# A change to a kernel

A Trainium2 kernel in raw Bass. Each change is traced through the code before it is run; then its result is given, and at the end why.

## The inputs

From the reference program:

~~~python
D_MODEL = 1024
BATCH = 1
SEQ = 256
DEPTH = 2
CHUNK = 64
Q_BLOCK = 128
N_MIXERS = 2
ATTN_HEADS = 8
ATTN_HEAD_DIM = 64
ATTN_WIDTH = ATTN_HEADS * 2 * ATTN_HEAD_DIM
ROPE_DIM = ATTN_HEAD_DIM // 4
ROPE_THETA = 500000.0
CONV_WIDTH = 3
CONV_CH = D_MODEL
D_FF = -(-8 * D_MODEL // (3 * 256)) * 256
ALPHA = (2 * DEPTH) ** 0.25
BETA = (8 * DEPTH) ** -0.25
N_ATTN_LAYERS = (DEPTH + 1) // 2
N_CONV_LAYERS = DEPTH // 2
LN_EPS = 1e-5
NEG_INF = -1e30
DEPTH_2 = 1
MIX_WIDTH = D_MODEL
N_MLSTM_HEADS = 4
MLSTM_HEAD_DIM = 128
MLSTM_WIDTH = N_MLSTM_HEADS * MLSTM_HEAD_DIM
N_SB_HEADS = 8
SB_HEAD_DIM = 64
SB_WIDTH = N_SB_HEADS * SB_HEAD_DIM
CONV_WIDTH_2 = 4
MLSTM_CHUNK = 128
SB_BLOCK = 128
PROJ_WIDTH = 4 * MLSTM_WIDTH + 2 * N_MLSTM_HEADS + 3 * SB_WIDTH
PROJ_SPLITS = (2 * MLSTM_WIDTH, 3 * MLSTM_WIDTH, 4 * MLSTM_WIDTH,
               4 * MLSTM_WIDTH + N_MLSTM_HEADS, 4 * MLSTM_WIDTH + 2 * N_MLSTM_HEADS)
MEM_TOKENS = 256
N_XATTN_HEADS = 4
PEER_HEADS = 8
def setup_inputs(seed=0):
    out = dict(first_inputs(seed))
    for name, value in second_inputs(seed + 1).items():
        if name != "x":
            out[name + "_2"] = value
    return out
def setup_inputs(seed=0):
    import zlib
    import numpy as np
    out = dict(_drawn_inputs(seed))
    spreads = {}
    factors = {'attn_lambda_q1': 4.624,
     'attn_lambda_k1': 3.393,
     'attn_lambda_q2': 8.0,
     'attn_subln_g': 5.514,
     'mix_norm_g_2': 2.765,
     'conv_b_2': 6.991,
     'igate_b_2': 64.0,
     'mlstm_norm_g_2': 5.313,
     'sb_norm_g_2': 5.862,
     'xattn_norm_g_2': 8.0,
     'mem_norm_g_2': 8.0,
     'ffn_norm_g_2': 53.854,
     'final_norm_g_2': 8.069}
    for name, (base, spread) in spreads.items():
        noise = np.random.default_rng([zlib.crc32(name.encode()), seed]).standard_normal(out[name].shape)
        drawn = base * np.exp(spread * noise) if base else spread * noise
        out[name] = __import__('jax').numpy.asarray(drawn.astype(out[name].dtype))
    for name, factor in factors.items():
        out[name] = (out[name] * factor).astype(out[name].dtype)
    return out
~~~

## The kernel

This version passes the check below. Parts that the changes do not touch are left out, as marked.

~~~python
import itertools
import numpy as np
import concourse.bass as bass
from concourse import mybir
from concourse.alu_op_type import AluOpType as ALU
F32 = mybir.dt.float32
BF16 = mybir.dt.bfloat16
F32R = mybir.dt.float32r
U32 = mybir.dt.uint32
ACT = mybir.ActivationFunctionType
AX = mybir.AxisListType.X
P = 128
D = 1024
KT = D // P
S = 256
FT = 22
CW = 2048
NR = 3
NS = 3
# ... lines 20 to 22 left out
US = 3
# ... lines 24 to 124 left out
def build(nc, a, out, ctx):
    def sem(name):
        return ctx.enter_context(nc.semaphore(name))
    at = [BASE]
    def sb(name, shape, dt=F32, off=None):
        size = int(np.prod(shape[1:])) * (2 if dt == BF16 else 4)
        size = -(-size // 32) * 32
        if off is None:
            off = at[0]
            at[0] += size
        else:
            o = off[0]
            off[0] += size
            assert off[0] <= nc.sbuf_usable_end, (name, off[0], nc.sbuf_usable_end)
            off = o
        return nc.alloc_sbuf_tensor_at(name, list(shape), dt, offset=off)
# ... lines 141 to 148 stand in the diff
    eps = sb("eps", [P, 2])
    lamv = sb("lamv", [P, 8])
    OX = at[0]
    raw += [sb("raw2", [P, CW])]
    wH = [sb(f"wH{i}", [P, CW], F32R) for i in range(NS)]
    wL = [sb(f"wL{i}", [P, CW], F32R) for i in range(NS)]
# ... lines 155 to 160 left out
    xk = sb("xk", [P, KT, S], off=o)
# ... lines 162 to 164 left out
    oH = sb("oH", [P, KT, S], F32R, off=[OW])
    oL = sb("oL", [P, KT, S], F32R, off=[OW + 8192])
# ... lines 167 to 169 left out
    KTt = sb("KT", [P, 8, S], off=o)
    V = sb("V", [P, 2, D], off=o)
    lq = sb("lq", [P, 4, 64], off=o)
    lpr = sb("lpr", [P, 2, 64], off=o)
    sub = sb("sub", [P, P], off=o)
    Sm = [sb(f"Sm{i}", [P, 2, S], off=o) for i in range(2)]
    AT = [sb(f"AT{i}", [P, 2, P], off=o) for i in range(2)]
# ... lines 177 to 182 stand in the diff
    rot = sb("rot", [P, 4, 64], off=o)
    o = [OW]
    fH = sb("fH", [P, FT, S], F32R, off=o)
    fL = sb("fL", [P, FT, S], F32R, off=o)
# ... lines 187 to 192 stand in the diff
    cw = sb("cw", [P, KT, 3], off=o)
    o = [OW]
    ct = sb("ct", [P, 8, 5], off=o)
    gwt = sb("gwt", [P, KT, 8], off=o)
    gwH = sb("gwH", [P, KT, 2, 32], F32R, off=[OV])
    gwL = sb("gwL", [P, KT, 2, 32], F32R, off=[OV + 2048])
# ... lines 199 to 279 left out
    half = [slice(0, 512), slice(512, D)]
# ... lines 281 to 285 left out
    def flat2(x):
        return x.rearrange("p a b -> p (a b)")
    s_raw = [sem(f"s_raw{i}") for i in range(NR)]
    s_gn = [sem(f"s_gn{i}") for i in range(NG)]
    s_u = [sem(f"s_u{i}") for i in range(UR)]
# ... lines 291 to 316 stand in the diff
    def low(n):
        return s_log if POOL_LOW[n] else s_lov
    def expert_low(n):
        if n == 0:
# ... lines 321 to 326 left out
    def row_done(r, name, k):
        if k < 3:
            return s_row, 3 * r + k + 1
        return s_used, max(n for n, (w, i) in enumerate(STREAM) if w == name) + 1
    def tensor(e):
        def weights(n, p):
            if p < PARTS[n]:
                e.wait_ge(low(n), LO[n] + p + 1)
        def turned(use, k):
            if use is not None and k % 4 == 0:
                e.wait_ge(s_tl, 4 * use + 3 + k // 4)
        def first_cols(n, bank, H, L, use):
            wh, wl = wH[n % NS], wL[n % NS]
            o = ps[bank][:, 0:S]
            e.wait_ge(s_tl, 4 * use + 1)
            for q in range(2):
                weights(n, q)
                e.wait_ge(s_th, 4 * use + 3 + q)
# ... lines 345 to 348 left out
                e.wait_ge(s_tl, 4 * use + 3 + q)
                for k in range(4 * q, 4 * q + 4):
                    w0 = k * 256
                    e.matmul(o, wh[:, w0:w0 + P], L[:, k, :], start=False, stop=k == KT - 1)
# ... lines 353 to 355 left out
        def cols(n, bank, off, wcol, H, L, fresh=True):
            wh, wl = wH[n % NS], wL[n % NS]
            o = ps[bank][:, off:off + S]
            for k in range(KT):
                w0 = k * 256 + wcol
                if fresh and k % 4 == 0:
                    weights(n, k // 4)
                e.matmul(o, wh[:, w0:w0 + P], H[:, k, :], start=k == 0, stop=False)
                e.matmul(o, wh[:, w0:w0 + P], L[:, k, :], start=False, stop=False)
                t = e.matmul(o, wl[:, w0:w0 + P], H[:, k, :], start=False, stop=k == KT - 1)
            return t
        def pair_cols(n, bank, H, L, use=None):
            if use is None:
                cols(n, bank, 0, 0, H, L)
            else:
# ... lines 371 to 376 stand in the diff
                for kk in range(4):
                    k = 4 * c + kk
                    if kk % 2 == 0:
                        weights(n + c, kk // 2)
                    if use is not None and k % 4 == 0:
                        e.wait_ge(s_tl, 4 * use + 3 + k // 4)
                    for t in range(2):
                        ts = slice(t * P, t * P + P)
                        if k == 0 and free[t] is not None:
                            e.wait_ge(free[t][0], free[t][1])
                        for m, (l, w) in enumerate(((xH, wh), (xH, wl), (xL, wh))):
                            r = e.matmul(ps[bank + t][:, :], l[:, k, ts], w[:, kk * 512:kk * 512 + 512],
                                         start=k == 0 and m == 0, stop=k == KT - 1 and m == 2)
                        if k == KT - 1 and t == 0:
                            r.then_inc(s_blk, 1)
                        if kk == 3 and t == 1:
                            r.then_inc(s_used, 1)
# ... lines 394 to 397 left out
        def rows(n, order, H, L, ready, free, tail=1, late=None):
            order = list(order)
            body = len(order) - tail
            def last_piece(i, t):
                wh, wl = wH[(n + i) % NS], wL[(n + i) % NS]
# ... lines 403 to 418 left out
            def piece(i, t, kk, begin):
                c, wh, wl = order[i], wH[(n + i) % NS], wL[(n + i) % NS]
# ... lines 421 to 434 left out
            for i in range(body):
# ... lines 436 to 441 left out
                piece(i, 1, 1, False).then_inc(s_used, 1)
                yield
            for t in range(2):
                for i in range(body, len(order)):
# ... lines 446 to 450 left out
                    if t == 1:
                        r.then_inc(s_used, 1)
                if t == 0:
                    yield
        def whole(g):
            for _ in g:
                pass
# ... lines 458 to 466 left out
        def memory(i, bank, use=None):
# ... lines 468 to 472 left out
            wh, wl = wH[n % NS], wL[n % NS]
# ... lines 474 to 488 left out
        def first_block():
            wh, wl = wH[0], wL[0]
# ... lines 491 to 537 left out
        def att_scores(u):
            hd, j = UNITS[u]
            nk = P * (j + 1)
            if u % 8 < 2:
                e.wait_ge(s_qkT, 2 * TURNED[1, hd // 4] + j + 1)
            if u:
                e.wait_ge(s_sm, u)
# ... lines 545 to 548 left out
        def att_turn(u):
            hd, j = UNITS[u]
            b, i = 6 + u % 2, u % 2
            e.wait_ge(s_Am, u + 1)
            if u < 2:
                e.wait_ge(s_qkT, 2 * TURNED[1, 0] + u + 1)
            elif u >= 6 and u % 4 == 2:
                e.wait_ge(s_oL, u // 4)
            else:
                e.wait_ge(s_Os, u - 1)
# ... lines 559 to 561 left out
        def att_out(u):
            hd, j = UNITS[u]
            b, i = 6 + u % 2, u % 2
            e.wait_ge(s_AT, u + 1)
            if u % 8 < 2:
                e.wait_ge(s_keep, 2 * KEPT[4 + hd // 4] + j + 1)
# ... lines 568 to 570 left out
        def att_join(g):
            b = 6
            e.wait_ge(s_on, g + 1)
            e.wait_ge(s_Os, 4 * g + 5 if g < 3 else 15)
# ... lines 575 to 577 left out
        def att_fill():
# ... lines 579 to 594 left out
            for i in range(M[0]):
                if i < 2:
                    e.wait_ge(s_qkT, 7 + i)
                else:
                    e.wait_ge(s_mem, i - 1)
                yield from memory(i, i % 2, T_MEM if i == 0 else None)
                yield
            yield from rows(first("wo"), range(4), oH, oL, (s_oH, s_oL, [c + 1 for c in range(4)]),
                            ((s_mem, 3), (s_mem, 2), (s_keep, 11), (s_keep, 12)))
# ... lines 604 to 615 left out
        whole(fill)
        def turn_cols(n, bank, use, nat, ready, more=(), free=0):
            for m, i in enumerate(more):
                e.wait_ge(s_add, free + m)
                whole(memory(i, m))
            turn(use, nat, ready)
            whole(pair_cols(n, bank, xH, xL, use))
        def swiglu(layer, ln, use, more, r):
# ... lines 624 to 632 stand in the diff
        n0 = first("cin")
        turn_cols(n0, 4, T_CIN, h, lambda j, q: (s_ln, 4 * LN_F0 + 2 * j + q + 1), range(M[1], M[2]), 4 * LN_F0 + 1)
        for c in range(1, 8):
            if c >= 4:
                e.wait_ge(s_up, c - 3)
            whole(pair_cols(n0 + c, 4 + c % 4, xH, xL))
        for c in range(4):
            for q in range(2):
                n = 2 * c + q
                if n < 4:
                    e.wait_ge(s_up, n + 5)
                else:
                    e.wait_ge(s_zv, n - 3)
                r = cols(n0 + 8 + c, 4 + n % 4, 0, q * P, xH, xL, q == 0)
                if q == 0:
                    r.then_inc(s_zc, 1)
                else:
                    r.then_inc(s_used, 1)
        whole(rows(first("cout"), range(4), fH, fL, (s_zH, s_zL, [2 * c + 2 for c in range(4)]),
                   ((s_mem, 5), (s_add, 4 * LN_F0 + 2), (s_add, 4 * LN_F0 + 3), (s_add, 4 * LN_F0 + 4)), 2))
# ... lines 653 to 656 left out
        e.wait_ge(s_mem, 7)
# ... lines 658 to 666 left out
        def st_logits(g):
            e.wait_ge(s_sq, 2 * g + 2)
            if g == 0:
                e.wait_ge(s_gv, GV_F)
                e.wait_ge(s_mem, 8)
                e.wait_ge(s_add, 4 * LN_F1 + 4)
# ... lines 673 to 707 left out
        def gates_turn():
            e.wait_ge(s_sq, 2)
            e.wait_ge(s_gv, GV_MAX)
# ... lines 711 to 851 left out
        def sub_scores(j, q):
            n = first("sk")
            wh, wl = wH[n % NS], wL[n % NS]
# ... lines 855 to 877 left out
        def expert_in(i):
            b, wh, wl = 4 + i % 2, uH[i % US], uL[i % US]
# ... lines 880 to 908 left out
        def expert_out(i):
            wh, wl = uH[(P + i) % US], uL[(P + i) % US]
# ... lines 911 to 922 left out
        def last_out(b):
            ts, qs_ = slice(b // 2 * P, b // 2 * P + P), slice(b % 2 * 512, b % 2 * 512 + 512)
            for i in range(P - LAST, P):
                wh, wl = uH[(P + i) % US], uL[(P + i) % US]
# ... lines 927 to 937 left out
    def scalar(e):
# ... lines 939 to 965 left out
        def whole(g):
            for _ in g:
                pass
# ... lines 969 to 1058 left out
        def att_scores(u):
            hd, j = UNITS[u]
            i, nk = u % 2, P * (j + 1)
            e.wait_ge(s_mx, u + 1)
            for c in range(2):
                r = e.activation(Sm[i][:, c, 0:nk], Sm[i][:, c, 0:nk], ACT.Exp, bias=sm[i][:, c:c + 1], accum_out=sm[i][:, 2 + c:3 + c])
            r.then_inc(s_ex, 1)
        def att_turn(u):
# ... lines 1067 to 1069 left out
            e.activation(flat2(AT[i][:, 0:j + 1, :]), ps[b][:, 0:P * (j + 1)], ACT.Copy).then_inc(s_AT, 1)
        def att_out(u):
# ... lines 1072 to 1074 left out
            e.activation(junk[:, 0:P], ps[b][:, S:S + P], ACT.Square, accum_out=ss[g][:, 0, n:n + 1]).then_inc(s_Os, 1)
        def att_norm(g):
            e.wait_ge(s_Os, 4 * g + 4)
            root(ss[g % 2][:, 1, :], ss[g % 2][:, 0, :], 1.0 / P, 0, s_atr)
        def att_join(g):
            e.wait_ge(s_ojn, g + 1)
            e.activation(oH[:, 2 * g:2 * g + 2, :], halves(ps[6]), ACT.Copy).then_inc(s_oH, 1)
# ... lines 1082 to 1122 left out
        whole(fill)
# ... lines 1124 to 1130 left out
                then()
            split(n + NS)
            for m, i in enumerate(more):
                memory(i, m)
# ... lines 1135 to 1141 stand in the diff
                    split(n0 + f + NS)
# ... lines 1143 to 1149 stand in the diff
            whole(take_rows(first(f"dn{layer}"), FT // 2, 2))
        swiglu(0, T_GU0, range(M[0], M[1]))
        cin = first("cin")
        layer_norm(LN_F0, 0)
        split(first("dn0") + FT // 2 + 2)
        layer_norm(LN_F0, 1)
        for c in range(8):
            b, i = 4 + c % 4, c % 2
            if c == 0:
                turn_cols(cin, T_CIN, xH, range(M[1], M[2]))
            else:
                split(cin + c + NS)
            e.wait_ge(s_used, cin + c + 1)
            if c >= 2:
                e.wait_ge(s_up, c - 1)
            e.activation(sg[i][:, :], ps[b][:, 0:S], ACT.Copy).then_inc(s_cg, 1)
        for n in range(8):
            if n % 2 == 0:
                split(cin + 8 + n // 2 + NS)
            e.wait_ge(s_zv, n + 1)
            e.activation(fH[:, n, :], fv[n % 2][:, :], ACT.Copy).then_inc(s_zH, 1)
# ... lines 1171 to 1181 left out
        def st_heads(w, c, bank):
            e.wait_ge(s_used, mixer(2 * w + c) + 1)
            e.activation(flat2((qs, ks)[w][:, 2 * c:2 * c + 2, :]), ps[bank], ACT.Copy, scale=0.125 if w == 0 else 1.0).then_inc(s_sq, 1)
        def keep_block(dst, bank, blk, n, fn, sig):
            for j in range(2):
                if j == 0:
                    e.wait_ge(s_blk, blk)
                else:
                    e.wait_ge(s_used, n + 2)
                e.activation(dst[:, j, :], ps[bank + j], fn).then_inc(sig, 1)
        def st_logits(g):
# ... lines 1193 to 1195 left out
            e.activation(zs[:, :, :], banks[:, 0:4, 0:384], ACT.Copy).then_inc(s_lz, 1)
            e.wait_ge(s_zm, g + 1)
            e.activation(ze[g][:, :, :], ze[g][:, :, :], ACT.Exp, scale=-1.0).then_inc(s_ac, 1)
            t = next(own)
            e.wait_ge(s_ac, t)
# ... lines 1201 to 1204 left out
        def st_out(g):
            e.wait_ge(s_sto, g + 1)
            e.activation(sO[:, :, :], ps[ST_BANK[g]].rearrange("p (j d) -> p j d", j=2), ACT.Copy).then_inc(s_ac, 1)
            t = next(own)
            e.wait_ge(s_ac, t)
# ... lines 1210 to 1212 left out
        def join(c, bank):
            e.wait_ge(s_ejn, JOINED[c])
            e.activation(eH[:, 2 * c:2 * c + 2, :], halves(ps[bank]), ACT.Copy).then_inc(s_eH, 1)
        def ml_conv(c, b):
            i = c % 2
            e.wait_ge(s_used, mixer(8 + c) + 1)
            if c >= 2:
# ... lines 1220 to 1226 stand in the diff
        def ml_scores(u):
            hd, j = MUNITS[u]
            i, nk = u % 2, P * (j + 1)
            e.wait_ge(s_wt, u + 1)
            e.activation(Wt[i][:, 0:nk], Wt[i][:, 0:nk], ACT.Exp, bias=gc[:, j, 0, hd:hd + 1]).then_inc(s_we, 1)
        def ml_turn(u):
            j, i, b = u % 2, u % 2, 4 + u % 4
            e.wait_ge(s_mlp, u + 1)
            e.activation(flat2(PT[i][:, 0:j + 1, :]), ps[b][:, 0:P * (j + 1)], ACT.Copy).then_inc(s_PT, 1)
# ... lines 1236 to 1238 left out
            if u:
                e.wait_ge(s_msq, u)
            e.activation(junk[:, 0:P], mO[g][:, n, :], ACT.Square, accum_out=s8[2 + g][:, 0, n:n + 1]).then_inc(s_msq, 1)
        def ml_norm(g):
# ... lines 1243 to 1249 stand in the diff
        st_heads(0, 0, 4)
        split(win + 1 + NS)
        e.wait_ge(s_gv, GV_ABS)
        e.activation(g1[:, :], g1[:, :], ACT.Exp, scale=-1.0).then_inc(s_ac, 1)
        t = next(own)
        e.wait_ge(s_ac, t)
# ... lines 1256 to 1258 left out
        e.wait_ge(s_gv, GV_SUM)
# ... lines 1260 to 1283 left out
        for c in range(4):
            e.wait_ge(s_cvq, c + 1)
            e.activation(qm[:, 2 * c:2 * c + 2, :], qm[:, 2 * c:2 * c + 2, :], ACT.Silu).then_inc(s_si, 1)
# ... lines 1287 to 1317 left out
        def x_query(c):
            e.wait_ge(s_used, xq0 + c + 1)
            e.activation(flat2(xq[:, 2 * c:2 * c + 2, :]), ps[c], ACT.Copy, scale=1.0 / 16).then_inc(s_xq, 1)
# ... lines 1321 to 1443 left out
    def vector(e):
        own = itertools.count(1)
        split_at = [0]
        def split(upto):
            while split_at[0] < min(upto, NCH):
# ... lines 1449 to 1452 left out
                for p in range(PARTS[n]):
                    c = part_cols(n, p)
                    e.wait_ge(s_hi, HI[n] + p + 1)
                    e.tensor_tensor(wL[n % NS][:, c], raw[n % NR][:, c], wH[n % NS][:, c].bitcast(F32), ALU.subtract).then_inc(s_lov, 1)
# ... lines 1457 to 1471 left out
        def whole(g):
            for _ in g:
                pass
        def turn(use, H, L, between=None):
            for j in range(2):
                if j == 1 and between is not None:
                    between()
                for q in range(2):
                    e.wait_ge(s_th, 4 * use + 2 * j + q + 1)
                    src = ps[4 + 2 * j + q].rearrange("p (k t) -> p k t", k=4)
                    d = slice(4 * q, 4 * q + 4), slice(j * P, j * P + P)
                    e.tensor_tensor(L[:, d[0], d[1]], src, H[:, d[0], d[1]].bitcast(F32), ALU.subtract).then_inc(s_tl, 1)
# ... lines 1484 to 1487 left out
        def rms(use, src, j, dst, name):
            e.wait_ge(s_rmr, 2 * use + j + 1)
            g = gain(name)
            for q in range(2):
                c = slice(512 * q, 512 * q + 512)
                e.scalar_tensor_tensor(dst[:, j, c], src[:, j, c], rs[:, j, 3:4], g[:, c], ALU.mult, ALU.mult).then_inc(s_nrm, 1)
        def ln_add(ln, r, name, j):
            for q in range(2):
# ... lines 1496 to 1498 left out
                e.scalar_tensor_tensor(hv, hv, ALPHA, ps[2 * j + q], ALU.mult, ALU.add, accum_out=mv[:, j, q:q + 1]).then_inc(s_add, 1)
            e.wait_ge(s_add, 4 * ln + 2 * j + 2)
            e.tensor_scalar(mv[:, j, 2:3], mv[:, j, 0:1], mv[:, j, 1:2], -1.0 / D, ALU.add, ALU.mult).then_inc(s_mean, 1)
        def ln_scale(ln, j, dst, g):
            gw = gain(g)
            e.wait_ge(s_mean, 2 * ln + j + 1)
            e.scalar_tensor_tensor(dst, h[:, j, :], mv[:, j, 2:3], gw[:, :], ALU.add, ALU.mult).then_inc(s_dv, 1)
            return next(own)
        def ln_shift(ln, j, src, scaled, b):
            bw = gain(b)
            e.wait_ge(s_lnr, 2 * ln + j + 1)
            e.wait_ge(s_dv, scaled)
            for q in range(2):
                e.scalar_tensor_tensor(h[:, j, half[q]], src[:, half[q]], rs[:, j, 1:2], bw[:, half[q]], ALU.mult, ALU.add).then_inc(s_ln, 1)
        e.memset(junk[:, 0:512], 0.0)
        e.memset(eps[:, 0:1], 1e-5)
        e.memset(eps[:, 1:2], 1e-6).then_inc(s_eps, 1)
        def first_part(p):
            c = part_cols(0, p)
            e.wait_ge(s_hi, HI[0] + p + 1)
            e.tensor_tensor(wL[0][:, c], raw[0][:, c], wH[0][:, c].bitcast(F32), ALU.subtract).then_inc(s_lov, 1)
        turn(T_X, xH, xL, lambda: first_part(0))
        first_part(1)
        split_at[0] = 1
        def rope(w, q):
            for j in range(2):
# ... lines 1525 to 1528 left out
                e.wait_ge(s_keep, 2 * KEPT[2 * w + q] + j + 1)
                e.wait_ge(s_cst, 16)
                if 2 * TURNED[w, q] + j:
                    e.wait_ge(s_rope, 2 * TURNED[w, q] + j)
                for n, name in enumerate(("cos", "sin")):
                    c = const(name)[:, j * P:j * P + 64].rearrange("p (g d) -> p g d", d=8)
                    e.tensor_tensor(r[n], both, c.unsqueeze(2).broadcast_to([P, 8, 2, 8]), ALU.mult).then_inc(s_dv, 1)
                    t = next(own)
                e.wait_ge(s_dv, t)
# ... lines 1538 to 1544 stand in the diff
        e.reduce_sum(lamv[:, 0:2], lpr[:, :, :], AX).then_inc(s_lams, 1)
        e.wait_ge(s_lame, 1)
        e.tensor_tensor(lamv[:, 4:5], lamv[:, 3:4], lamv[:, 2:3], ALU.subtract).then_inc(s_dv, 1)
        t = next(own)
# ... lines 1549 to 1555 stand in the diff
            rms(RM_MEM, nat, j, nat2, "mem")
        whole(take_blocks(2))
        rope(0, 0)
        turn(T_MEM, mH, mL)
        v0 = take_blocks(4)
# ... lines 1561 to 1563 left out
        def att_scores(u):
# ... lines 1565 to 1567 left out
            mk = const("amask")[:, j * S:j * S + nk].unsqueeze(1).broadcast_to([P, 2, nk])
            e.wait_ge(s_sco, u + 1)
            e.tensor_tensor(sv, banks[:, 4:6, 0:nk], mk, ALU.add).then_inc(s_sm, 1)
            e.wait_ge(s_sm, u + 1)
            e.tensor_reduce(m[:, 0:2], sv, AX, ALU.max, negate=True).then_inc(s_mx, 1)
            e.wait_ge(s_ex, u + 1)
# ... lines 1574 to 1576 left out
            e.tensor_scalar(m[:, 6:7], m[:, 5:6], lamv[:, 5:6], None, ALU.mult).then_inc(s_dv, 1)
            next(own)
            e.tensor_scalar(Sm[i][:, 0, 0:nk], Sm[i][:, 0, 0:nk], m[:, 4:5], None, ALU.mult).then_inc(s_dv, 1)
# ... lines 1580 to 1583 left out
            e.scalar_tensor_tensor(Am[i][:, 0:nk], Sm[i][:, 1, 0:nk], m[:, 6:7], Sm[i][:, 0, 0:nk], ALU.mult, ALU.add).then_inc(s_Am, 1)
        def att_norm(g):
            s = ss[g % 2]
            e.wait_ge(s_atr, g + 1)
# ... lines 1588 to 1590 left out
            r.then_inc(s_on, 1)
        def att_join(g):
            e.wait_ge(s_oH, g + 1)
            e.tensor_tensor(oL[:, 2 * g:2 * g + 2, :], halves(ps[6]), oH[:, 2 * g:2 * g + 2, :].bitcast(F32), ALU.subtract).then_inc(s_oL, 1)
# ... lines 1595 to 1643 left out
        def turn_cols(n, use, H, L, then=None):
            turn(use, H, L)
            if then is not None:
                then()
            split(n + NS)
# ... lines 1649 to 1663 stand in the diff
        swiglu(0, T_GU0)
        add_norm(LN_F0, R_DN0, "dn0", "ln2g0", "ln2b0", first("dn0") + FT // 2 + 2)
        cin = first("cin")
        for i in range(2):
            e.memset(up[i][:, 0:2], 0.0).then_inc(s_dv, 1)
            pad = next(own)
        for c in range(8):
            b, i = 4 + c % 4, c % 2
            if c == 0:
                turn_cols(cin, T_CIN, xH, xL)
            else:
                split(cin + c + NS)
            e.wait_ge(s_cg, c + 1)
            e.tensor_tensor(up[i][:, 2:S + 2], sg[i][:, :], ps[b][:, S:2 * S], ALU.mult).then_inc(s_up, 1)
            e.wait_ge(s_up, c + 1)
            if c == 0:
                e.wait_ge(s_cw, 16)
                e.wait_ge(s_dv, pad)
            e.tensor_scalar(yc[:, c, :], up[i][:, 0:S], cw[:, c, 0:1], None, ALU.mult).then_inc(s_dv, 1)
            t = next(own)
            for q in (1, 2):
                e.wait_ge(s_dv, t)
                e.scalar_tensor_tensor(yc[:, c, :], up[i][:, q:S + q], cw[:, c, q:q + 1], yc[:, c, :], ALU.mult, ALU.add).then_inc(s_dv, 1)
                t = next(own)
        e.wait_ge(s_dv, t)
        for n in range(8):
# ... lines 1690 to 1693 left out
            else:
                e.wait_ge(s_used, cin + 8 + n // 2 + 1)
            if n >= 2:
                e.wait_ge(s_zH, n - 1)
            e.tensor_tensor(fv[i][:, :], yc[:, n, :], ps[b][:, 0:S], ALU.mult).then_inc(s_zv, 1)
            e.wait_ge(s_zH, n + 1)
            e.tensor_tensor(fL[:, n, :], fv[i][:, :], fH[:, n, :].bitcast(F32), ALU.subtract).then_inc(s_zL, 1)
# ... lines 1701 to 1716 left out
        def st_logits(g):
            e.wait_ge(s_lz, g + 1)
            e.scalar_tensor_tensor(ze[g][:, :, :], zs[:, :, :], -1.0, zs[:, :, :], ALU.mult, ALU.max).then_inc(s_zm, 1)
            e.wait_ge(s_ll, g + 1)
            e.scalar_tensor_tensor(ze[g][:, :, :], zs[:, :, :], 0.0, ze[g][:, :, :], ALU.max, ALU.add).then_inc(s_dv, 1)
# ... lines 1722 to 1724 left out
            e.tensor_tensor(ze[g][:, :, 0:S], ze[g][:, :, 0:S], keep, ALU.mult).then_inc(s_zk, 1)
            e.tensor_tensor(zs[:, :, 0:S], zs[:, :, 0:S], sneg, ALU.add).then_inc(s_dv, 1)
            return next(own)
        def st_sums(g, masked):
            e.wait_ge(s_sts, g + 1)
            e.wait_ge(s_dv, masked)
            e.scalar_tensor_tensor(zs[:, :, :], banks[:, 0:4, 0:384], -1.0, zs[:, :, :], ALU.mult, ALU.add).then_inc(s_za, 1)
        def st_out(g):
# ... lines 1733 to 1737 left out
            e.tensor_tensor(sv, sv, s[:, 1, :].unsqueeze(2).broadcast_to([P, 8, 64]), ALU.mult).then_inc(s_dv, 1)
# ... lines 1739 to 1741 left out
            e.tensor_tensor(sO[:, :, :], sO[:, :, :], gr, ALU.mult).then_inc(s_sn, 1)
        def join(c, bank):
            e.wait_ge(s_eH, JOINED[c])
            e.tensor_tensor(eL[:, 2 * c:2 * c + 2, :], halves(ps[bank]), eH[:, 2 * c:2 * c + 2, :].bitcast(F32), ALU.subtract).then_inc(s_eL, 1)
# ... lines 1746 to 1763 left out
        def ml_scores(u):
# ... lines 1765 to 1767 left out
            e.tensor_tensor(Wt[i][:, 0:nk], ps[b][:, S:S + nk], const("cmask")[:, j * S:j * S + nk], ALU.add).then_inc(s_wt, 1)
# ... lines 1769 to 1773 left out
            e.scalar_tensor_tensor(Pm[i][:, 0:nk], ps[b][:, 0:nk], float(P) ** -0.5, Wt[i][:, 0:nk], ALU.mult, ALU.mult, accum_out=d[:, 0:1]).then_inc(s_pm, 1)
            e.wait_ge(s_pm, u + 1)
            e.scalar_tensor_tensor(d[:, 3:4], d[:, 0:1], -1.0, d[:, 0:1], ALU.mult, ALU.max).then_inc(s_dv, 1)
# ... lines 1777 to 1783 left out
        def ml_out(u):
# ... lines 1785 to 1790 left out
            e.scalar_tensor_tensor(mO[g][:, n, :], ps[b][:, S:S + P], dn[u % 4][:, 2:3], og[:, j, hd * P:hd * P + P], ALU.mult, ALU.mult).then_inc(s_mo, 1)
        def ml_norm(g):
            s, hg = s8[2 + g], gain("heads")
            e.wait_ge(s_mlr, g + 1)
            for n in range(4):
                r = e.scalar_tensor_tensor(mO[g][:, n, :], mO[g][:, n, :], s[:, 1, n:n + 1], hg[:, (2 * g + n // 2) * P:(2 * g + n // 2) * P + P], ALU.mult, ALU.mult)
# ... lines 1797 to 1799 left out
        split(win + 1)
        def gate_weights():
            e.wait_ge(s_gwh, 1)
            e.tensor_tensor(gwL[:, :, :, 0:4], gwt[:, :, :].rearrange("p k (g n) -> p k g n", g=2),
# ... lines 1804 to 1810 stand in the diff
        e.scalar_tensor_tensor(g1[:, :], g_f[:, :], -1.0, g_f[:, :], ALU.mult, ALU.max).then_inc(s_gv, 1)
        split(win + 1 + NS)
        e.wait_ge(s_gx, GX_LN)
        e.scalar_tensor_tensor(g1[:, :], g_f[:, :], 0.0, g2[:, :], ALU.min, ALU.subtract).then_inc(s_dv, 1)
# ... lines 1815 to 1819 left out
        e.tensor_tensor_scan(gB[:, :], g2[:, :], g1[:, :], 0.0, ALU.mult, ALU.add).then_inc(s_dv, 1)
        t = next(own)
        e.wait_ge(s_dv, t)
        e.tensor_tensor(gi_i[:, :], gi_i[:, :], gB[:, :], ALU.subtract).then_inc(s_gv, 1)
# ... lines 1824 to 1826 left out
        e.tensor_tensor_scan(gmm[:, :], g1[:, :], gi_i[:, :], 0.0, ALU.add, ALU.max).then_inc(s_gv, 1)
        e.wait_ge(s_gv, GV_MAX)
        e.tensor_tensor(gng[:, :], gB[:, :], gmm[:, :], ALU.add).then_inc(s_gv, 1)
# ... lines 1830 to 1837 left out
        e.tensor_copy(gc[:, :, 1, :], gcv[:, :, 1, :]).then_inc(s_gcd, 1)
# ... lines 1839 to 1861 left out
        e.wait_ge(s_gcd, 1)
# ... lines 1863 to 1876 left out
        def add_rows(use, r, name, j):
            for q in range(2):
# ... lines 1879 to 1881 left out
                e.tensor_tensor(hv, hv, ps[2 * j + q], ALU.add).then_inc(s_add, 1)
# ... lines 1883 to 2104 left out
        def out_add(j, q):
            e.wait_ge(s_fo, 2 * j + q + 1)
            e.wait_ge(s_hs, 32)
            hv = hb[:, j, half[q]]
            e.tensor_tensor(hv, hv, ps[2 * j + q], ALU.add).then_inc(s_add, 1)
        def out_scale(j, q):
            e.wait_ge(s_rmr, 2 * RM_OUT + j + 1)
            e.wait_ge(s_gl, 16)
            e.scalar_tensor_tensor(pnl[:, j, half[q]], hb[:, j, half[q]], rs[:, j, 3:4], gl[:, half[q]], ALU.mult, ALU.mult).then_inc(s_fin, 1)
# ... lines 2114 to 2121 left out
    def gpsimd(e):
        def gain(n, after=None):
# ... lines 2124 to 2127 left out
            e.dma_start(gn[n % NG][:, :], a["gains"][n:n + 1, :].broadcast_to([P, D])).then_inc(s_gn[n % NG], 16)
        pause = {6: (s_rope, 4), first("xq") + 2: (s_nrm, 4 * RM_XQ + 4)}
        def split(lo, hi):
            for n in range(lo, hi):
# ... lines 2132 to 2135 left out
                for p in range(PARTS[n]):
                    c = part_cols(n, p)
                    e.wait_ge(s_hi, HI[n] + p + 1)
                    for c0 in range(c.start, c.stop, PW):
                        d = slice(c0, c0 + PW)
                        r = e.tensor_tensor(wL[n % NS][:, d], raw[n % NR][:, d], wH[n % NS][:, d].bitcast(F32), ALU.subtract)
                    r.then_inc(s_log, 1)
        gain(0, (s_raw[2], 16))
        gain(1, (s_nrm, 4 * RM_MEM + 4))
# ... lines 2145 to 2148 left out
        gain(4, (s_ln, 4 * LN_A0 + 4))
        gain(5)
        split(cut[1], cut[2])
        gain(6, (s_ln, 4 * LN_F0 + 4))
        gain(7)
        e.dma_start(cw[:, :, :], a["convw"]).then_inc(s_cw, 16)
        split(cut[2], cut[3])
        gain(8, (s_ln, 4 * LN_A1 + 4))
        gain(9)
# ... lines 2158 to 2164 stand in the diff
        split(cut[4], cut[5])
        gain(12, (s_nrm, 4 * RM_MIX + 4))
        gain(10)
        gain(11)
        split(cut[5], cut[6])
        def usplit(n):
            k = n % UR
            e.wait_ge(s_uh, n + 1)
            for c0 in range(0, UW // 2 if n else UW, PW):
                d = slice(c0, c0 + PW)
                r = e.tensor_tensor(uL[n % US][:, d], raw[k // 2][:, (k % 2) * UW + c0:(k % 2) * UW + c0 + PW], uH[n % US][:, d].bitcast(F32), ALU.subtract)
            r.then_inc(s_ulg, 1)
        def expert_gate(i):
# ... lines 2178 to 2185 left out
            e.tensor_tensor(halves(ga[i % NA][:, :]), halves(st[i % 4][:, :]), G[:, :, out_row(i), :], ALU.mult).then_inc(s_ga, 1)
        e.wait_ge(s_used, NCH - 2)
        usplit(0)
        e.wait_ge(s_used, NCH - 1)
# ... lines 2190 to 2194 left out
    def sync(e):
        def fetch(n):
            name, i = STREAM[n]
            if n >= NR:
                m = n - NR
                e.wait_ge(s_hi, HI[m] + PARTS[m])
                e.wait_ge(low(m), LO[m] + PARTS[m])
            e.dma_start(raw[n % NR][:, :], a[name][i]).then_inc(s_raw[n % NR], 16)
        for j in range(2):
            e.dma_start(h[:, j, :], a["x"][:, j, :]).then_inc(s_x[j], 16)
# ... lines 2205 to 2211 stand in the diff
        fetch(NR + 1)
        for n in range(NR + 2, NCH):
            fetch(n)
        def expert(n):
# ... lines 2216 to 2220 left out
            elif n % 2 == 0:
                m = NCH - 3 + k // 2
                e.wait_ge(s_hi, HI[m] + PARTS[m])
# ... lines 2224 to 2232 left out
        e.wait_ge(s_add, 4 * AD_PEER + 4)
        e.dma_start(hs, h[:, :, :]).then_inc(s_hs, 16)
# ... lines 2235 to 2248 left out
        e.dma_start(hb[:, :, :], hs).then_inc(s_hs, 16)
        e.dma_start(gl[:, :], a["gains"][len(GAINS):len(GAINS) + 1, :].broadcast_to([P, D])).then_inc(s_gl, 16)
        for j in range(2):
            for q in range(2):
                e.wait_ge(s_fin, 2 * j + q + 1)
                e.dma_start(out[j][:, 512 * q:512 * q + 512], pnl[:, j, 512 * q:512 * q + 512]).then_inc(s_out, 16)
        e.wait_ge(s_out, 64)
# ... lines 2256 to 2352 left out
~~~

## The check

Each version is built for the chip and then run in the instruction-level simulator with its race detector on. The run must end, and the outputs must be finite and agree with the reference within bounds. A version can fail by a data race, a semaphore race, a deadlock, NaN or inf, wrong values, a read of memory that it has not written, or a refusal by the build. The simulator fills memory that was never written with NaN and refuses most reads of bytes that still belong to an earlier tile.

## Change 1, to the kernel above

~~~diff
--- before.py
+++ after.py
@@ -141,8 +141,8 @@
     banks = ctx.enter_context(nc.psum_tensor("banks", [P, 8, 512], F32))
     ps = [banks[:, i, :] for i in range(8)]
     raw = [sb(f"raw{i}", [P, CW]) for i in range(2)]
-    xH = sb("xH", [P, KT, S], F32R)
-    xL = sb("xL", [P, KT, S], F32R)
+    xHL = sb("xHL", [P, KT, 2, S], F32R)
+    xH, xL = xHL[:, :, 0, :], xHL[:, :, 1, :]
     ident = sb("ident", [P, P])
     mv = sb("mv", [P, 2, 4])
     rs = sb("rs", [P, 2, 4])
@@ -177,6 +177,7 @@
     Og = [sb(f"Og{i}", [P, 4, P], off=o) for i in range(2)]
     mH = sb("mH", [P, KT, S], F32R, off=o)
     mL = sb("mL", [P, KT, S], F32R, off=o)
+    OA = o[0]
     Am = [sb(f"Am{i}", [P, S], off=o) for i in range(2)]
     sm = [sb(f"sm{i}", [P, 8], off=o) for i in range(2)]
     ss = [sb(f"ss{i}", [P, 2, 4], off=o) for i in range(2)]
@@ -187,6 +188,9 @@
     tmp = [sb(f"tmp{i}", [P, D], off=[o[0] + 4096 * i]) for i in range(2)]
     sg = [sb(f"sg{i}", [P, S], off=o) for i in range(2)]
     fv = [sb(f"fv{i}", [P, S], off=o) for i in range(2)]
+    fc = [sb(f"fc{i}", [P, 2, S], off=o) for i in range(2)]
+    o = [OA]
+    ft = [sb(f"ft{i}", [P, 2, S], off=o) for i in range(2)]
     o = [OW + 8192]
     yc = sb("yc", [P, KT, S], off=o)
     up = [sb(f"up{i}", [P, S + 2], off=o) for i in range(2)]
@@ -291,26 +295,26 @@
     s_st = [sem(f"s_st{i}") for i in range(4)]
     s_rb = [sem(f"s_rb{i}") for i in range(4)]
     s_x = [sem(f"s_x{i}") for i in range(2)]
-    (s_id, s_cst, s_lam, s_sub, s_memd, s_cw, s_c4, s_gw, s_hs, s_gl, s_out) = (
-        sem(n) for n in ("s_id", "s_cst", "s_lam", "s_sub", "s_memd", "s_cw", "s_c4", "s_gw", "s_hs", "s_gl", "s_out"))
+    (s_id, s_cst, s_lam, s_memd, s_cw, s_gw, s_hs, s_gl, s_out) = (
+        sem(n) for n in ("s_id", "s_cst", "s_lam", "s_memd", "s_cw", "s_gw", "s_hs", "s_gl", "s_out"))
     (s_used, s_tp, s_blk, s_row, s_qkp, s_sco, s_apt, s_avo, s_ojn, s_zc, s_gwm, s_gct, s_stl, s_sts, s_sto, s_ejn,
      s_mls, s_mlp, s_mlo, s_xs, s_xt, s_xov, s_scp, s_pkp, s_gm, s_ui, s_vi, s_fo) = (sem(n) for n in (
          "s_used", "s_tp", "s_blk", "s_row", "s_qkp", "s_sco", "s_apt", "s_avo", "s_ojn", "s_zc", "s_gwm", "s_gct", "s_stl",
          "s_sts", "s_sto", "s_ejn", "s_mls", "s_mlp", "s_mlo", "s_xs", "s_xt", "s_xov", "s_scp", "s_pkp", "s_gm", "s_ui",
          "s_vi", "s_fo"))
-    (s_ac, s_hi, s_th, s_keep, s_lame, s_rmr, s_lnr, s_qkT, s_ex, s_AT, s_Os, s_atr, s_oH, s_mem, s_sg, s_fH, s_cg, s_zH,
+    (s_ac, s_hi, s_th, s_keep, s_lame, s_rmr, s_lnr, s_qkT, s_ex, s_AT, s_Os, s_atr, s_fc, s_oH, s_mem, s_sg, s_fH, s_cg, s_zH,
      s_sq, s_gx, s_vs, s_vm, s_og, s_lz, s_ll, s_la, s_ssq, s_str, s_eH, s_qp, s_qi, s_si, s_we, s_PT, s_msq, s_mlr, s_gwh,
      s_xq, s_xe, s_xT, s_aH, s_qH, s_uh, s_sc, s_gex, s_G, s_ge, s_gH) = (sem(n) for n in (
-         "s_ac", "s_hi", "s_th", "s_keep", "s_lame", "s_rmr", "s_lnr", "s_qkT", "s_ex", "s_AT", "s_Os", "s_atr", "s_oH",
+         "s_ac", "s_hi", "s_th", "s_keep", "s_lame", "s_rmr", "s_lnr", "s_qkT", "s_ex", "s_AT", "s_Os", "s_atr", "s_fc", "s_oH",
          "s_mem", "s_sg", "s_fH", "s_cg", "s_zH", "s_sq", "s_gx", "s_vs", "s_vm", "s_og", "s_lz", "s_ll", "s_la",
          "s_ssq", "s_str", "s_eH", "s_qp", "s_qi", "s_si", "s_we", "s_PT", "s_msq", "s_mlr", "s_gwh",
          "s_xq", "s_xe", "s_xT", "s_aH",
          "s_qH", "s_uh", "s_sc", "s_gex", "s_G", "s_ge", "s_gH"))
-    (s_dv, s_eps, s_lov, s_tl, s_lams, s_nrm, s_ln, s_rope, s_sm, s_mx, s_Am, s_on, s_oL, s_add, s_mean, s_fv, s_fL, s_up,
+    (s_dv, s_eps, s_lov, s_tl, s_lams, s_nrm, s_ln, s_rope, s_sm, s_mx, s_Am, s_on, s_oL, s_add, s_mean, s_ft, s_fv, s_fL, s_up,
      s_zv, s_zL, s_gv, s_gcd, s_zm, s_zk, s_za, s_hsm, s_sn, s_eL, s_cvq, s_wt, s_pm, s_mo, s_mn, s_gwl,
      s_xm, s_xp, s_aL, s_qL, s_ulv, s_cd, s_pk, s_pkk, s_hot, s_gL, s_fin) = (sem(n) for n in (
          "s_dv", "s_eps", "s_lov", "s_tl", "s_lams", "s_nrm", "s_ln", "s_rope", "s_sm", "s_mx", "s_Am", "s_on", "s_oL",
-         "s_add", "s_mean", "s_fv", "s_fL", "s_up", "s_zv", "s_zL", "s_gv", "s_gcd",
+         "s_add", "s_mean", "s_ft", "s_fv", "s_fL", "s_up", "s_zv", "s_zL", "s_gv", "s_gcd",
          "s_zm", "s_zk", "s_za", "s_hsm", "s_sn", "s_eL", "s_cvq", "s_wt", "s_pm", "s_mo", "s_mn", "s_gwl", "s_xm", "s_xp", "s_aL",
          "s_qL", "s_ulv", "s_cd", "s_pk", "s_pkk", "s_hot", "s_gL", "s_fin"))
     s_log, s_ulg, s_iob, s_ga = (sem(n) for n in ("s_log", "s_ulg", "s_iob", "s_ga"))
@@ -371,6 +375,19 @@
                 first_cols(n, bank, H, L, use)
             yield
             cols(n, bank, S, P, H, L, False).then_inc(s_used, 1)
+        def wide_cols(n, bank):
+            wh, wl = wH[n % NS], wL[n % NS]
+            for q in range(2):
+                o = ps[bank + q]
+                for k in range(KT):
+                    w = slice(k * 256 + q * P, k * 256 + q * P + P)
+                    if q == 0 and k % 4 == 0:
+                        weights(n, k // 4)
+                    if k < KT - 1:
+                        e.matmul(o, wh[:, w], flat2(xHL[:, k, :, :]), start=k == 0, stop=False)
+                    e.matmul(o[:, 0:S], wl[:, w], xHL[:, k, 0, :], start=False, stop=False)
+                r = e.matmul(o, wh[:, w], flat2(xHL[:, k, :, :]), start=False, stop=True)
+            r.then_inc(s_used, 1)
         def blocks(n, bank, free, use=None, begin=0):
             for c in range(begin, 2):
                 wh, wl = wH[(n + c) % NS], wL[(n + c) % NS]
@@ -624,9 +641,11 @@
             n0 = first(f"gu{layer}")
             turn_cols(n0, 4, use, h, lambda j, q: (s_ln, 4 * ln + 2 * j + q + 1), more, 4 * ln + 1)
             for f in range(1, FT):
-                if f >= 4:
-                    e.wait_ge(s_fv, FT * layer + f - 3)
-                whole(pair_cols(n0 + f, 4 + f % 4, xH, xL))
+                if f == 2:
+                    e.wait_ge(s_fv, FT * layer + 1)
+                if f >= 3:
+                    e.wait_ge(s_ft, 2 * ((FT - 1) * layer + f - 2))
+                wide_cols(n0 + f, 4 + 2 * (f % 2))
             whole(rows(first(f"dn{layer}"), range(FT // 2), fH, fL, (s_fH, s_fL, [FT * layer + 2 * c + 2 for c in range(FT // 2)]),
                        ((s_mem, more[0] + 1), (s_add, 4 * ln + 2), (s_add, 4 * ln + 3), (s_add, 4 * ln + 4)), 2))
         swiglu(0, LN_A0, T_GU0, range(M[0], M[1]), R_DN0)
@@ -1135,7 +1154,7 @@
         def swiglu(layer, use, more):
             n0 = first(f"gu{layer}")
             for f in range(FT):
-                b, i, n = 4 + f % 4, f % 2, FT * layer + f
+                b, i, n, m = 4 + 2 * (f % 2), f % 2, FT * layer + f, (FT - 1) * layer + f - 1
                 if f == 0:
                     turn_cols(n0, use, xH, more)
                 else:
@@ -1143,7 +1162,13 @@
                 e.wait_ge(s_used, n0 + f + 1)
                 if f >= 2:
                     e.wait_ge(s_fv, n - 1)
-                e.activation(sg[i][:, :], ps[b][:, 0:S], ACT.Silu).then_inc(s_sg, 1)
+                if f:
+                    for q in range(2):
+                        e.activation(fc[i][:, q, :], ps[b + q][:, S:2 * S], ACT.Copy).then_inc(s_fc, 1)
+                    e.wait_ge(s_ft, 2 * m + 1)
+                    e.activation(sg[i][:, :], ft[i][:, 0, :], ACT.Silu).then_inc(s_sg, 1)
+                else:
+                    e.activation(sg[i][:, :], ps[b][:, 0:S], ACT.Silu).then_inc(s_sg, 1)
                 e.wait_ge(s_fv, n + 1)
                 e.activation(fH[:, f, :], fv[i][:, :], ACT.Copy).then_inc(s_fH, 1)
             exp_ln()
@@ -1220,7 +1245,7 @@
                 e.wait_ge(s_cvq, c - 1)
             e.activation(qp[i][:, :, 3:S + 3], ps[b].rearrange("p (a t) -> p a t", a=2), ACT.Copy).then_inc(s_qp, 1)
             if c == 0:
-                e.wait_ge(s_c4, 16)
+                e.wait_ge(s_gw, 64)
             for q in range(2):
                 e.activation(qm[:, 2 * c + q, :], ps[b][:, q * S:q * S + S], ACT.Identity,
                              scale=ct[:, 4 * q + c, 3:4], bias=ct[:, 4 * q + c, 4:5]).then_inc(s_qi, 1)
@@ -1243,7 +1268,7 @@
             e.wait_ge(s_msq, 4 * g + 4)
             root(s8[2 + g][:, 1, 0:4], s8[2 + g][:, 0, 0:4], 1.0 / P, 1, s_mlr)
         def gate_weights():
-            e.wait_ge(s_gw, 48)
+            e.wait_ge(s_gw, 64)
             e.wait_ge(s_gwl, 1)
             e.activation(gwH[:, :, :, 0:4], gwt[:, :, :].rearrange("p k (g n) -> p k g n", g=2), ACT.Copy).then_inc(s_gwh, 1)
         turn_cols(win, T_WIN, xH, range(M[3], 8), gate_weights)
@@ -1538,7 +1563,7 @@
                 e.tensor_tensor(x1, r[0][:, :, 0, :], r[1][:, :, 1, :], ALU.subtract)
                 e.tensor_tensor(x2, r[0][:, :, 1, :], r[1][:, :, 0, :], ALU.add).then_inc(s_rope, 1)
         whole(take_blocks(0))
-        e.wait_ge(s_lam, 16)
+        e.wait_ge(s_lam, 32)
         e.tensor_tensor(lpr[:, :, :], lq[:, 0:2, :], lq[:, 2:4, :], ALU.mult).then_inc(s_dv, 1)
         t = next(own)
         e.wait_ge(s_dv, t)
@@ -1549,7 +1574,6 @@
         e.wait_ge(s_dv, t)
         e.tensor_scalar(lamv[:, 5:6], lamv[:, 4:5], LAM0, None, ALU.subtract).then_inc(s_dv, 1)
         next(own)
-        e.wait_ge(s_sub, 16)
         e.tensor_scalar(sub[:, :], sub[:, :], 1.0 - LAM0, None, ALU.mult).then_inc(s_dv, 1)
         lam_sub = next(own)
         for j in range(2):
@@ -1649,15 +1673,19 @@
         def swiglu(layer, use):
             n0 = first(f"gu{layer}")
             for f in range(FT):
-                b, i, n = 4 + f % 4, f % 2, FT * layer + f
+                b, i, n, m = 4 + 2 * (f % 2), f % 2, FT * layer + f, (FT - 1) * layer + f - 1
                 if f == 0:
                     turn_cols(n0, use, xH, xL)
                 else:
                     split(n0 + f + NS)
+                    for q in range(2):
+                        e.wait_ge(s_fc, 2 * m + q + 1)
+                        e.tensor_tensor(ft[i][:, q, :], ps[b + q][:, 0:S], fc[i][:, q, :], ALU.add).then_inc(s_ft, 1)
+                    e.wait_ge(s_ft, 2 * m + 2)
                 e.wait_ge(s_sg, n + 1)
                 if f >= 2:
                     e.wait_ge(s_fH, n - 1)
-                e.tensor_tensor(fv[i][:, :], sg[i][:, :], ps[b][:, S:2 * S], ALU.mult).then_inc(s_fv, 1)
+                e.tensor_tensor(fv[i][:, :], sg[i][:, :], ft[i][:, 1, :] if f else ps[b][:, S:2 * S], ALU.mult).then_inc(s_fv, 1)
                 e.wait_ge(s_fH, n + 1)
                 e.tensor_tensor(fL[:, f, :], fv[i][:, :], fH[:, f, :].bitcast(F32), ALU.subtract).then_inc(s_fL, 1)
             whole(take_rows(first(f"dn{layer}"), FT // 2, 2))
@@ -1804,7 +1832,7 @@
                             gwH[:, :, :, 0:4].bitcast(F32), ALU.subtract).then_inc(s_gwl, 1)
         turn_cols(win, T_WIN, xH, xL, gate_weights)
         e.wait_ge(s_gwm, 1)
-        e.wait_ge(s_gw, 48)
+        e.wait_ge(s_gw, 64)
         e.tensor_scalar(gi_i[:, :], ps[0][0:4, 0:S], gbt[:, 0:1], None, ALU.add)
         e.tensor_scalar(g_f[:, :], ps[0][32:36, 0:S], gbt[:, 1:2], None, ALU.add).then_inc(s_gv, 1)
         e.wait_ge(s_gv, GV_F)
@@ -2158,7 +2186,7 @@
         split(cut[3], cut[4])
         sig, v = row_done(R_DN1, "dn1", 3)
         e.wait_ge(sig, v)
-        e.dma_start(ct[:, :, :], a["conv4"]).then_inc(s_c4, 16)
+        e.dma_start(ct[:, :, :], a["conv4"]).then_inc(s_gw, 16)
         e.dma_start(gwt[:, :, :], a["gatew"]).then_inc(s_gw, 16)
         e.dma_start(gbt[:, :], a["gateb"]).then_inc(s_gw, 16)
         e.dma_start(selt[:, :, :], a["sel"]).then_inc(s_gw, 16)
@@ -2205,7 +2233,7 @@
         for n in range(1, NR):
             fetch(n)
         e.dma_start(flat2(lq[:, :, :]), a["lam"].broadcast_to([P, 256])).then_inc(s_lam, 16)
-        e.dma_start(sub[:, :], a["subg"].broadcast_to([P, P])).then_inc(s_sub, 16)
+        e.dma_start(sub[:, :], a["subg"].broadcast_to([P, P])).then_inc(s_lam, 16)
         e.dma_start(nat[:, :, :], a["mem"]).then_inc(s_memd, 16)
         fetch(NR)
         e.dma_start(cst[:, :], a["consts"]).then_inc(s_cst, 16)
~~~

### Trace

**1. Hunks in order.**
- `xH`, `xL` become interleaved views of `xHL` [P, 8, 2, 256], still 16384 bytes per partition.
- `OA` is taken after `mL`. `fc[0..1]` (2048 bytes each) go after `fv`, and `ft[0..1]` go at `OA`.
- Semaphores: `s_lam` absorbs `s_sub`, `s_gw` absorbs `s_c4`, and `s_fc`, `s_ft` are new.
- `wide_cols` is added on the tensor queue. swiglu chunks f ≥ 1 use bank pairs 4/5 and 6/7 with new waits.
- Scalar swiglu gains two Copies into `fc`, and Silu reads `ft`.
- Waits move to `s_gw` 64 (three places) and `s_lam` 32. The `s_sub` wait is removed.
- Vector swiglu gains two adds into `ft`.
- The DMAs of `ct` and `sub` signal the merged semaphores.

**2. The layout of `xHL`.** Is the wide operand legal? `flat2(xHL[:, k, :, :])` is [P, 2, 256] flattened. The strides 256 and 1 merge into 512 contiguous elements. The Trainium skill's tensor engine page allows a 128×512 moving operand, and 512 fp32 outputs fill exactly one bank. `xH[:, k, :]` starts at k·512 elements and `xL[:, k, :]` 256 later. `turn` writes `L[:, d[0], d[1]]` and reads `H[...]...bitcast(F32)`, which are slices with a larger k stride and the same element size. Partitions remain dim 0. Uses of `xH` that flatten k with t would break, but none is printed; some lines are left out.

**3. Arithmetic of `wide_cols`.** For q=0, w is k·256..+127, the gate columns; q=1 gives the next 128, the up columns.
- k=0: wide `start=True` writes wh·H to 0:256 and wh·L to 256:512. The narrow wl·H then adds to 0:256.
- k=3: both accumulate.
- k=7: the wide one is skipped inside the `if`. The narrow one runs with `stop=False`, then the wide one after the loop runs with `stop=True` and w for k=7.

Every k gets three products, once each. The only `start` covers the whole bank, so no later clear drops a partial sum. The sum of the two halves is the old three-product result.

**4. Readiness of operands.** f=1 has no wait on `s_tl`. Could xL be incomplete? f=0 ran `first_cols`, which waits `4 * use + 3 + q` up to 4·use+4, all four turn pieces. `weights` is called at k=0 and k=4 for q=0, and q=1 comes later on the same queue. `s_used` rises once per chunk on the last matmul, and matmuls complete in order, so the slot count stays.

**5. Bank reuse on tensor.**
- f=1 writes 6 and 7. Their last users are the turn pieces j=1, with scalar reads before `s_th` and vector reads before `s_tl`, which reached 4·use+4.
- f=2 writes 4 and 5. It waits `s_fv` FT·layer+1. The f=0 multiply reads ps[4] and itself waited `s_sg`, after Silu's read. Bank 5 was last read by the turn.
- f=3, layer 0, waits `s_ft` 2·1=2. f=1 has m=0 and ends at 2.
- f=12 waits 20. f=10 has m=9 and ends at 2·9+2=20.
- f=21, layer 1, waits 2·(21+19)=80. f=19 has m=21+18=39 and ends at 80.

The counts name precisely the last vector read of the pair, and that read waited for scalar's copy through `s_fc`.

**6. Scalar against vector in one bank.** Scalar reads ps[b] and increments `s_fc` to 2m+1. Vector then reads ps[b] while scalar reads ps[b+1], a different bank. Vector reads ps[b+1] only after 2m+2. Tensor is in the other pair. The PSUM collision rule by bank is respected. For f=0 the read of `ps[b][:, S:2 * S]` still follows `s_sg`. Each `ft` add has one PSUM input and one SBUF input, which satisfies the vector limit on PSUM inputs.

**7. Cyclic waits.** Scalar f: `s_used`, `s_fv` n−1, copies, `s_ft` 2m+1, Silu, `s_fv` n+1. Vector f: split, `s_fc`, adds, `s_sg`, multiply, `s_fH`. Layer 0, f=1: copies raise `s_fc` to 2, vector raises `s_ft` to 2, Silu raises `s_sg` to 2, multiply raises `s_fv` to 2, and `fH` raises `s_fH` to 2. The chain advances. The split of chunk n0+f+2 needs the slot of chunk n0+f−1, whose matmuls precede f. Tensor at f needs only work of f−2. No cycle appears.

**8. Reuse of `fc`, `ft`, `sg`.** Scalar writing `fc[i]` at f≥2 waited `s_fv` n−1, so the multiply of f−2 is complete; vector issued it after waiting `s_ft` 2m+2 on both adds of f−2. Vector overwriting `ft[i][:, 0, :]` at f follows its wait on `s_sg` of f−2, the Silu that read it. `ft[i][:, 1, :]` was read by the multiply of f−2, and vector later waited `s_fH` for f−2, which follows that `s_fv`. The multiply reads `ft` after its own wait on 2m+2, so the same-engine read after write is covered.

**9. Does `fc` overlap `tmp`?** `tmp` does not advance `o`: tmp0 is o..o+4096 and tmp1 is o+4096..o+8192. `sg` and `fv` take 4096 bytes, so `fc` is exactly tmp1's range and ends where tmp1's assertion already held. Vector's norm reads of tmp1 precede the last `s_ln`; tensor waited for it in the turn, and scalar's `fc` write waits `s_used` n0+2. At the end, norm writes to tmp1 follow the down rows, which need every `fL`, so all `fc` traffic is over. That overlap is ordered both ways.

**10. `ft` at `OA`.** It covers `Am`, `sm`, `ss`, `rot` (2048+64+64+1024 = 3200 bytes) plus 896 more. Those are attention scratch, finished before the norm that follows the output projection and feeds swiglu. `mH` and `mL`, read by `memory` during swiglu, end at `OA` and are spared. What stands above by absolute offset depends on left-out lines. The sb assertion guards the end; the growth is small and the total cannot be formed.

**11. Merged semaphores.** `s_lam` gets two DMAs for 32, and the wait is for the full 32 before both `lq` and `sub` are read. `s_gw` gets ct, gwt, gbt and selt, 64 in all; all printed waits ask for 64. A partial wait would be the shared-semaphore hazard of the DMA page, but none is printed. Vector's `sub` scaling comes after the `s_lam` wait on its own queue, so the dropped wait is replaced. `s_fc` is raised by scalar only and `s_ft` by vector only, so each value has one meaning. The number of semaphores is unchanged.

**12. Weighing.** No fault was found. The riskiest new access is tensor's overwrite of a bank pair at f, closed by `e.wait_ge(s_ft, 2 * ((FT - 1) * layer + f - 2))`. Next is `fc` over tmp1, closed by the `s_used` wait. The remaining doubt lies in unprinted uses of `xH` as a whole tensor and in the neighbours of `OA`. The forecast is a pass.

Verdict before the run: it passes the check (chance of passing: 87 in 100).

### Result

The version passed the check. It also gave the right result on a Trainium2 chip.

## Why change 1 passed

A near version read memory that it had not written, or went out of bounds:

~~~text
RuntimeError: Attempt to read data for sbuf tensor mH_89 (id: 46) accessed memory that's potentially conflicting with
  - ft0_108 (line 140, 
~~~

From that version to this one:

~~~diff
--- before.py
+++ after.py
@@ -178,4 +178,5 @@
     mH = sb("mH", [P, KT, S], F32R, off=o)
     mL = sb("mL", [P, KT, S], F32R, off=o)
+    OA = o[0]
     Am = [sb(f"Am{i}", [P, S], off=o) for i in range(2)]
     sm = [sb(f"sm{i}", [P, 8], off=o) for i in range(2)]
@@ -189,4 +190,5 @@
     fv = [sb(f"fv{i}", [P, S], off=o) for i in range(2)]
     fc = [sb(f"fc{i}", [P, 2, S], off=o) for i in range(2)]
+    o = [OA]
     ft = [sb(f"ft{i}", [P, 2, S], off=o) for i in range(2)]
     o = [OW + 8192]
~~~

The place most easily broken is the home of `ft`. `mH` and `mL` stay live past swiglu: `turn_cols` calls `memory(i, m)` for `range(M[0], M[1])` inside swiglu and for `range(M[1], M[2])` at `cin`, after `ft` has been written. `OA = o[0]` is taken straight after `mL`, and `o = [OA]` puts `ft` there, so its 4096 bytes begin where `mL` ends. They cover `Am`, `sm`, `ss` and `rot` (3200 bytes) and 896 bytes more.

The near version lacks those two lines, so `ft0` followed `fc` directly, and the message names the pair: a read of `mH` meets bytes given to `ft0`. `fc` itself is safe: `sg` and `fv` take 4096 bytes, so `fc` fills exactly the range of `tmp[1]`, which the passing kernel already used beside a live `mH`.

In PSUM, `e.wait_ge(s_ft, 2 * ((FT - 1) * layer + f - 2))` frees each bank pair from f=3 on: 2 at f=3 of layer 0, 80 at f=21 of layer 1, each the last add of f−2.

The deciding rule comes from the message: bytes still read under one tensor's name may not be given to another in between.

The trace in hindsight. The forecast was right. Step 10 decided it: `mH` and `mL` "end at `OA` and are spared", the very overlap that the near version's message shows. It ranked that below the bank overwrite of step 5, whose counts 2, 20 and 80 recount correctly.

Step 8 is false in one place: "on both adds of f−2" for f≥2. At f=2 the earlier chunk is f=0, which has no adds and never touches `ft` or `fc`; the statement holds from f=3, and nothing else depends on it.

Step 10's account of what lies above `OA`, and step 2's of flattened uses of `xH`, rested on left-out lines. The pass settles both for the simulator, and the right result on the chip agrees.

To carry over. When new scratch is placed by offset over old buffers, check which tensors under it are still read during and after its use, here `mH` and `mL` read by `memory` inside and after swiglu. An assertion on the end of SBUF does not show that.
